# A change to a kernel

A Trainium2 kernel in raw Bass. Each change is traced through the code before it is run; then its result is given, and at the end why.

## The inputs

From the reference program:

~~~python
D_MODEL = 1024
BATCH = 1
SEQ = 1024
DEPTH = 2
DEC_BATCH = 8
DEC_SEQ = 4
PAST_LEN = 512
PAGE_SIZE = 128
HEAD_DIM = 128
N_MIXERS = 2
DIL_GROUPS = ((128, 1), (512, 4), (2048, 16))
N_GROUPS = len(DIL_GROUPS)
HEADS_PER_GROUP = 4
N_HEADS_A = N_GROUPS * HEADS_PER_GROUP
WIDTH_A_QKV = N_HEADS_A * HEAD_DIM
WIDTH_A_OUT = HEADS_PER_GROUP * HEAD_DIM
N_MEM = 256
MEM_HEADS = 4
WIDTH_MEM = MEM_HEADS * HEAD_DIM
N_HEADS_B = 8
WIDTH_B = N_HEADS_B * HEAD_DIM
CONV_W = 4
CHUNK = 64
BRANCH_A = WIDTH_A_OUT + WIDTH_MEM
BRANCH_B = WIDTH_B + WIDTH_MEM
IN_A = 3 * WIDTH_A_QKV + WIDTH_MEM + BRANCH_A
IN_B = 3 * WIDTH_B + 2 * N_HEADS_B + WIDTH_MEM + BRANCH_B
N_LAYERS_A = (DEPTH + 1) // 2
N_LAYERS_B = DEPTH // 2
N_BUCKETS = 32
MAX_EXACT = N_BUCKETS // 2
MAX_DIST = 2048
EPS = 1e-6
NEG = -1e30
SCALE = HEAD_DIM ** -0.5
kernel_name = 'dilated_swa_gated_delta_hybrid_step'
_drawn_inputs = setup_inputs
def setup_inputs(seed: int = 0) -> dict:
    key = jax.random.key(seed)
    ks = iter(jax.random.split(key, 32))
    def nrm(shape, scale):
        return jax.random.normal(next(ks), shape, jnp.float32) * scale
    def win(g):
        return (N_LAYERS_A, DEC_BATCH, min(DIL_GROUPS[g][0], PAST_LEN), HEADS_PER_GROUP, HEAD_DIM)
    mem_shape = (DEPTH, DEC_BATCH, N_MEM, MEM_HEADS, HEAD_DIM)
    dt = jnp.exp(jax.random.uniform(next(ks), (N_LAYERS_B, N_HEADS_B), jnp.float32,
                                    math.log(1e-3), math.log(1e-1)))
    return {
        'x_prompt': nrm((BATCH, SEQ, D_MODEL), 1.0),
        'x_sample': nrm((DEC_BATCH, DEC_SEQ, D_MODEL), 1.0),
        'cache_win_k0': nrm(win(0), 1.0),
        'cache_win_v0': nrm(win(0), 1.0),
        'cache_win_k1': nrm(win(1), 1.0),
        'cache_win_v1': nrm(win(1), 1.0),
        'cache_win_k2': nrm(win(2), 1.0),
        'cache_win_v2': nrm(win(2), 1.0),
        'state_conv': nrm((N_LAYERS_B, DEC_BATCH, CONV_W - 1, 3 * WIDTH_B), 1.0),
        'state_delta': nrm((N_LAYERS_B, DEC_BATCH, N_HEADS_B, HEAD_DIM, HEAD_DIM), 0.1),
        'cache_mem_k': nrm(mem_shape, 1.0),
        'cache_mem_v': nrm(mem_shape, 1.0),
        'mem_prompt': nrm((BATCH, N_MEM, D_MODEL), 1.0),
        'norm_w': 1.0 + nrm((DEPTH, D_MODEL), 0.02),
        'final_norm_w': 1.0 + nrm((D_MODEL,), 0.02),
        'rel_bias': nrm((N_BUCKETS, N_HEADS_A), 0.5),
        'w_in_a': nrm((N_LAYERS_A, D_MODEL, IN_A), D_MODEL ** -0.5),
        'w_out_a': nrm((N_LAYERS_A, BRANCH_A, D_MODEL), BRANCH_A ** -0.5),
        'w_in_b': nrm((N_LAYERS_B, D_MODEL, IN_B), D_MODEL ** -0.5),
        'conv_w': nrm((N_LAYERS_B, CONV_W, 3 * WIDTH_B), CONV_W ** -0.5),
        'a_log': jnp.log(jax.random.uniform(next(ks), (N_LAYERS_B, N_HEADS_B), jnp.float32, 1.0, 16.0)),
        'dt_bias': jnp.log(jnp.expm1(dt)),
        'o_norm_w': 1.0 + nrm((N_LAYERS_B, HEAD_DIM), 0.02),
        'w_out_b': nrm((N_LAYERS_B, BRANCH_B, D_MODEL), BRANCH_B ** -0.5),
        'w_mem_kv': nrm((DEPTH, D_MODEL, 2 * WIDTH_MEM), D_MODEL ** -0.5),
    }
def setup_inputs(seed=0):
    import zlib
    import numpy as np
    out = dict(_drawn_inputs(seed))
    spreads = {}
    factors = {}
    for name, (base, spread) in spreads.items():
        noise = np.random.default_rng([zlib.crc32(name.encode()), seed]).standard_normal(out[name].shape)
        drawn = base * np.exp(spread * noise) if base else spread * noise
        out[name] = jnp.asarray(drawn.astype(out[name].dtype))
    for name, factor in factors.items():
        out[name] = (out[name] * factor).astype(out[name].dtype)
    return out
~~~

## The kernel

This version passes the check below. Parts that the changes do not touch are left out, as marked.

~~~python
import math
from contextlib import ExitStack
import numpy as np
import concourse.bass as bass
from concourse import mybir
from concourse.alu_op_type import AluOpType as ALU
F32 = mybir.dt.float32
ACT = mybir.ActivationFunctionType
AX = mybir.AxisListType.X
P = 128
D = 1024
KD = D // P
SEQ = 1024
NT = SEQ // P
NB, DT = 8, 4
NS = NB * DT
TOK = SEQ + NS
E = 128
H = 4
GROUPS = ((128, 1), (512, 4), (2048, 16))
PAST = 512
# ... lines 22 to 33 left out
RING = 4
# ... lines 35 to 38 left out
    half = NBUCKET // 2
# ... lines 40 to 45 left out
def shape_constants():
# ... lines 47 to 61 left out
    new = [one_hot(t - tn, tn <= t), one_hot(0 * (t - tn), tn == t), one_hot(0 * (t - tn), tn == t)]
# ... lines 63 to 86 left out
class Chain:
    def __init__(self, nc, eng, name):
        self.eng, self.sem, self.n = eng, nc.alloc_semaphore(name), 0
# ... lines 90 to 93 left out
class Ring:
    def __init__(self, nc, tile, block_of):
        self.slots, self.block_of, self.begun = tile, block_of, 0
        self.loaded = [nc.alloc_semaphore(f"weights_loaded{i}") for i in range(RING)]
        self.used = nc.alloc_semaphore("weights_used")
    def load(self, sp, end):
        for b in range(self.begun, end):
            after(sp, self.used, b - RING + 1)
            sp.dma_start(self.slots[:, b % RING, :, :],
                         self.block_of(b).rearrange("(k p) c -> p k c", p=P)).then_inc(self.loaded[b % RING], 16)
        self.begun = max(self.begun, end)
    def wait(self, pe, b):
        pe.wait_ge(self.loaded[b % RING], 16 * (b // RING + 1))
def build(nc, ins, outs):
# ... lines 108 to 119 left out
    sb = nc.alloc_sbuf_tensor("arena", [P, size], F32)
    at = [0]
    def take(*shape, rows=P):
        n = int(np.prod(shape))
        v = sb[0:rows, at[0]:at[0] + n]
        at[0] += n
        assert at[0] <= size, at
        if len(shape) == 2:
            v = v.rearrange("p (a b) -> p a b", b=shape[1])
        elif len(shape) == 3:
            v = v.rearrange("p (a b c) -> p a b c", b=shape[1], c=shape[2])
        return v
    mats = take(NMATS, P)
    mat = lambda m: mats[:, m, :]
    ident = mat(M_ID)
    hT_at = at[0]
    hT = take(KD, TOK)
    brT = take(12, TOK)
    NMB = 8
    B0 = NMB
    NSTAGE = 4 * H
    BM = B0 + 3 * NSTAGE
    B1 = BM + NMB
# ... lines 143 to 169 left out
    ring = Ring(nc, take(RING, KD, P), weight_block)
# ... lines 171 to 174 left out
    qs, ks, vs = take(3, P), take(3, P), take(3, P)
    qms = take(P)
# ... lines 177 to 181 left out
    rbase = at[0]
# ... lines 183 to 187 left out
    w_out_in = [nc.alloc_semaphore(f"w_out_in{l}") for l in range(2)]
    w_out_late = nc.alloc_semaphore("w_out_late")
    phase_sems = []
    def sem(name):
        phase_sems.append(nc.alloc_semaphore(name))
        return phase_sems[-1]
# ... lines 194 to 197 left out
    at[0] = rbase
# ... lines 199 to 214 left out
    WO_EARLY = (0, 1, 2, 7)
    const_in, tab_in, mats_in = (nc.alloc_semaphore(n) for n in ("const_in", "tab_in", "mats_in"))
# ... lines 217 to 237 left out
    at[0] = rbase
    xs, wb, junk = take(NT + 3, D), take(D), take(D)
# ... lines 240 to 247 left out
    x_in = [sem(f"in_x_loaded{n}") for n in range(NT + 3)]
    (eps_set, id_in, w_in, sq, root, normed, tr, ev_a, ev_v, mem_ev, mem_tr, mem_tev, rel_in, rel_set, tab_mm) = (
        sem(f"in_{n}") for n in ("eps_set", "ident", "w_in", "sq", "root", "normed", "tr", "ev_a", "ev_v", "mem_read",
                                 "mem_turned", "mem_turned_read", "rel_in", "rel_set", "table_mm"))
    tab_row, tab_out = nc.alloc_semaphore("table_row"), nc.alloc_semaphore("table_out")
    tab_copied, b2_set = nc.alloc_semaphore("table_copied"), nc.alloc_semaphore("b2_set")
# ... lines 254 to 263 left out
    def tables_in(pool):
# ... lines 265 to 267 left out
        for h in range(H):
            pool.dma_start(bias_s[h * NS:(h + 1) * NS].rearrange("p g c -> p (g c)"),
                           sampb[h].unsqueeze(0).to_broadcast([NB, DT, 6 * P])).then_inc(tab_in, 16)
# ... lines 271 to 278 left out
    with nc.Block() as block:
        @block.sync
        def _(sp):
            def x_load(n):
                sp.dma_start(xs[0:rows_in(n), n], load_in(n)).then_inc(x_in[n], 16)
# ... lines 284 to 288 left out
            sp.dma_start(wb, norm_w[0].unsqueeze(0).to_broadcast([P, D])).then_inc(w_in, 16)
# ... lines 290 to 310 left out
        def _(pe):
# ... lines 312 to 341 left out
            def mem_block(b):
# ... lines 343 to 345 left out
                ring.wait(pe, b)
# ... lines 347 to 350 left out
                i.then_inc(ring.used, 1)
# ... lines 352 to 363 left out
        def _(act):
            def rooted(n):
                r = rows_in(n)
                act.wait_ge(x_in[n], 16)
                nc.scalar.activation(junk[0:r], xs[0:r, n], ACT.Square, accum_out=stat[0:r, n:n + 1]).then_inc(sq, 1)
                act.wait_ge(sq, n + 1)
                nc.scalar.activation(stat[0:r, 16 + n:17 + n], stat[0:r, n:n + 1], ACT.Sqrt,
                                     scale=1.0 / D, bias=epsc[0:r]).then_inc(root, 1)
            act.wait_ge(eps_set, 1)
            for kind, n in FRONT:
# ... lines 374 to 381 left out
                elif kind == "block":
                    if n < 2:
                        rooted(n)
                    act.wait_ge(ring.used, n + 1)
# ... lines 386 to 390 left out
        def _(dve):
            own = Chain(nc, dve, "in_dve")
            def norm(n):
# ... lines 394 to 398 left out
                nc.vector.scalar_tensor_tensor(out=xs[0:r, n], in0=xs[0:r, n], scalar=stat[0:r, 32 + n:33 + n],
                                               in1=wb[0:r], op0=ALU.mult, op1=ALU.mult).then_inc(normed, 1)
# ... lines 401 to 425 left out
            mem_turned(NMB - 1)
        @block.gpsimd
# ... lines 428 to 433 stand in the diff
        if g != 1:
            return v[:, u * P:(u + 1) * P]
# ... lines 436 to 439 left out
    m1_ev, m1_tr, m1_tev = (sem(f"mem1_{n}") for n in ("read", "turned", "turned_read"))
    (pj_done, pj_read, sc_done, sc_read, mx_done, p_done, p_norm, t_done, t_read, pv_done, o_read,
     og_out, og_in, comb_w, comb_e, comb_o) = (sem(n) for n in (
# ... lines 443 to 445 left out
    kv_out = stored["kv"]
# ... lines 447 to 456 left out
    with nc.Block() as block:
        @block.sync
        def _(sp):
            ring.load(sp, B0 + 6)
            for s in range(NSTAGE):
# ... lines 462 to 479 left out
                if g in (1, 2):
# ... lines 481 to 491 left out
                    after(sp, comb_o, h)
                    sp.dma_start(og[g][:, :, :], part[g - 1].rearrange("(n p) c -> p n c", p=P)).then_inc(og_in, 16)
                if s == NSTAGE - 2:
# ... lines 495 to 501 stand in the diff
        def _(pe):
            def piece(s, j, ks=range(KD)):
                i, part_ = j // 3, j % 3
                b = 3 * s + i
                if ks[0] == 0:
                    if part_ == 0:
                        ring.wait(pe, B0 + b)
                    after(pe, pj_read, 3 * b + part_ - 2)
                for k in ks:
                    m = nc.tensor.matmul(bank[part_][:, 0:PART], ring.slots[:, (B0 + b) % RING, k, :],
                                         part_in(k, part_), start=k == 0, stop=k == KD - 1)
                if ks[-1] == KD - 1:
                    m.then_inc(pj_done if part_ < 2 else ring.used, 1)
# ... lines 515 to 518 left out
            def mem_block(b):
                ring.wait(pe, BM + b)
# ... lines 521 to 524 left out
                m.then_inc(ring.used, 1)
# ... lines 526 to 577 left out
            for s in range(NSTAGE):
# ... lines 579 to 606 left out
                if g == 3:
                    pe.wait_ge(comb_o, h + 1)
# ... lines 609 to 611 left out
        def _(act):
            def piece(s, j):
# ... lines 614 to 622 left out
                else:
                    act.wait_ge(ring.used, B0 + b + 1)
# ... lines 625 to 652 left out
            for s in range(NSTAGE):
# ... lines 654 to 656 left out
                for u in range(8):
# ... lines 658 to 666 left out
                    else:
                        act.wait_ge(ring.used, BM + u + 1)
# ... lines 669 to 673 left out
        def _(dve):
# ... lines 675 to 678 left out
            def top(s, u):
# ... lines 680 to 689 left out
                i.then_inc(sc_read, 1)
                dve.wait_ge(sc_read, x + 1)
# ... lines 692 to 738 left out
            for s in range(NSTAGE):
# ... lines 740 to 773 left out
                if g == 3:
                    for t in range(4):
                        e = EBASE[3] + 56 * h + 8 + t
                        dve.wait_ge(t_done, e + 1)
                        nc.vector.tensor_tensor(brT[:, h, t * 256:(t + 1) * 256], tB[e % 2][:, 0:256],
                                                qkv[:, s % 2, 1, t * 256:(t + 1) * 256], ALU.mult).then_inc(t_read, 1)
        @block.gpsimd
        def _(pool):
            own = Chain(nc, pool, "pool_a")
            tables_in(pool)
# ... lines 784 to 789 stand in the diff
                own(nc.gpsimd.tensor_tensor(ocomb[:, :, :], og[0][:, :, 0:E], w(0), ALU.mult))
                own(nc.gpsimd.tensor_tensor(og[1][:, :, 0:E], og[1][:, :, 0:E], w(1), ALU.mult))
# ... lines 792 to 853 stand in the diff
    wba = upper[:, 0:256].rearrange("p (k c) -> p k c", c=32)
# ... lines 855 to 868 stand in the diff
        return Z[a][g][:, b if ts is None else b * DT + ts, h * NS:(h + 1) * NS]
    rows = lambda n: P if n < NT else NS
    BY0, BT0, BK0, BS, BV = 0, 2, 4, 6, 7
# ... lines 872 to 877 stand in the diff
    (w_in, yd, ya, sq, root, nm, tr, eva, evv, spd, spr) = (sem(f"wa_{n}") for n in (
        "norm_w_in", "y_done", "y_added", "squared", "root", "normed", "x_turned", "read_act", "read_dve",
# ... lines 880 to 885 stand in the diff
        return u if 0 <= u < NUNIT else None
    def event(t, phase):
        u = t - BEGIN - phase
        return u // 16 - 1 if u >= 16 and u % 16 == 0 and u // 16 <= NT - 1 else None
    SQ_AT, NM_AT, TURN_AT, EV_AT = 1, 2, 6, 8
# ... lines 891 to 914 stand in the diff
            sp.dma_start(crow, state_conv[0].rearrange("b w c -> (b w) c")).then_inc(gate_in, 16)
            sp.dma_start(wba[:, :, 0:16], w_in_b[0][:, 3 * WB:3 * WB + 2 * HB].rearrange("(k p) c -> p k c", p=P)
                         ).then_inc(gate_in, 16)
# ... lines 918 to 921 left out
            sp.wait_ge(vd, NTL[0] + NTL[1])
            ring.load(sp, B1 + RING)
        @block.gpsimd
        def _(pool):
            def x_load(n):
                if n >= 2:
                    pool.wait_ge(nm, n - 1)
                    pool.wait_ge(xout, 16 * (n - 1))
                pool.dma_start(xs[0:rows(n), n % 2], x0_of(n)).then_inc(ldx[n % 2], 16)
# ... lines 931 to 945 stand in the diff
                    m = dsts[g].shape[2]
                    for h in range(H):
                        pool.dma_start(dsts[g][0, :, m - DT:m, h, :], src[g][h * NS:(h + 1) * NS, :]).then_inc(outd, 16)
# ... lines 949 to 953 left out
        def _(pe):
            def turn_bank(name):
                w = turns[name]
                after(pe, krd[w % 2], w // 2)
                return bank[BK0 + w % 2]
            def scores(a, i):
# ... lines 960 to 967 stand in the diff
                    x = nc.tensor.matmul(bank[BS][h * NS:(h + 1) * NS, g * P:(g + 1) * P], own_rows(a, i, h),
                                         kT[:, w % 2, h * P:(h + 1) * P],
                                         start=i == in_set[a][g][0], stop=i == in_set[a][g][-1])
                x.then_inc(std, 1)
            def turn_probs(a):
                pe.wait_ge(sn, a + 1)
                for part_ in range(2 - a):
                    o = turn_bank(("probs", a, part_))
                    n = 4 if not part_ and not a else 2
# ... lines 977 to 986 stand in the diff
                    if not a:
# ... lines 988 to 994 stand in the diff
                kind, a, i = steps[t]
                if kind == "new":
                    o = turn_bank(("new", 0, i))
                    for g in range(3):
                        x = nc.tensor.transpose(o[:, g * P:(g + 1) * P], (ks, vs)[i][:, g, :], ident)
                    x.then_inc(ktd, 1)
                    if i:
                        for g in range(3):
                            x = nc.tensor.matmul(bank[BV][:, g * P:(g + 1) * P], qs[:, g, :], ks[:, g, :],
                                                 start=True, stop=True)
# ... lines 1005 to 1014 stand in the diff
                elif kind == "val":
                    values(a, i)
            def sums_turned(a):
                pe.wait_ge(oc, a + 1)
                nc.tensor.transpose(turn_bank(("sum", a, 0))[:, 0:P], osum, ident).then_inc(ktd, 1)
            def x_turned(n):
# ... lines 1021 to 1024 left out
                for k in range(KD):
                    i = nc.tensor.transpose(bank[BT0 + k // 4][:, (k % 4) * r:(k % 4 + 1) * r],
                                            xo[0:r, n % 2, k * P:(k + 1) * P], ident[0:r, 0:r])
                    if k % 4 == 3:
                        i.then_inc(tr, 1)
            def out_unit(t):
                if event(t, TURN_AT) is not None:
# ... lines 1032 to 1045 stand in the diff
            while t < LAST:
                paired = t + 1 < LAST and kind_at(t) in ("key", "val") and kind_at(t + 1) == kind_at(t)
                both = (t, t + 1) if paired else (t,)
                for x in both:
                    if x < len(steps):
# ... lines 1051 to 1053 left out
                for x in both:
                    if kind_at(x) == "key":
                        scores(*steps[x][1:])
                    elif kind_at(x) == "sum":
# ... lines 1058 to 1075 left out
        def _(act):
            def squared(n):
# ... lines 1078 to 1081 left out
                nc.scalar.activation(junk[0:r], xs[0:r, n % 2], ACT.Square, accum_out=stat[0:r, n:n + 1]).then_inc(sq, 1)
                act.wait_ge(sq, n + 1)
                nc.scalar.activation(stat[0:r, 16 + n:17 + n], stat[0:r, n:n + 1], ACT.Sqrt,
# ... lines 1085 to 1090 stand in the diff
            for t in range(LAST):
                s = steps[t] if t < len(steps) else None
                if s and s[0] == "key" and turns[s] % 2 == 0:
                    w, j = turns[s], nth[s[1:]]
                    act.wait_ge(ktd, w + 1)
# ... lines 1096 to 1108 left out
            for half in range(2):
                act.wait_ge(spd, half + 1)
                nc.scalar.copy(junk[:, half * 512:(half + 1) * 512], bank[BY0 + half][:, :]).then_inc(spr, 1)
# ... lines 1112 to 1115 left out
        def _(dve):
            own = Chain(nc, dve, "wa_dve")
            def add(n, half):
# ... lines 1119 to 1124 left out
                nc.vector.tensor_tensor(xs[0:r, n % 2, c], y[0:r, :], xs[0:r, n % 2, c], ALU.add).then_inc(ya, 1)
            def normed(n):
# ... lines 1127 to 1131 left out
                    dve.wait_ge(mem_out, 64)
                after(dve, tr, 2 * (n - 1))
                nc.vector.scalar_tensor_tensor(out=xo[0:r, n % 2], in0=xs[0:r, n % 2], scalar=stat[0:r, 32 + n:33 + n],
# ... lines 1135 to 1140 stand in the diff
            def row_max(a):
                last = nth[(a, NTL[a] - 1)]
                dve.wait_ge(std, last + 1)
                v = lambda b: b[:, 0:SETS[a][2] * P].rearrange("p (g c) -> p g c", c=P)
# ... lines 1145 to 1159 left out
            def probs_spread(a):
                for part_ in range(2 - a):
                    w = turns[("probs", a, part_)]
                    b = bank[BK0 + w % 2]
                    dve.wait_ge(ktd, w + 1)
                    n = 4 if not part_ and not a else 2
                    for k in range(n):
                        src = b[:, k * P:(k + 1) * P]
                        x = 4 * part_ + k
                        if a:
                            nc.vector.tensor_copy(spread(1, x), gathered(1, x, src)).then_inc(ptv, 1)
# ... lines 1171 to 1174 left out
                        else:
                            nc.vector.tensor_copy(spread(0, x // 2), gathered(0, x // 2, src)).then_inc(ptv, 1)
                    dve.wait_ge(ptv, (4, 6)[part_] if not a else 8)
                    nc.vector.tensor_copy(sm_[:, a, 3:4], epsc).then_inc(krd[w % 2], 1)
            def sums(a):
                w = turns[("sum", a, 0)]
                dve.wait_ge(vd, nth[(a, NTL[a] - 1)] + 1)
                if a:
                    dve.wait_ge(ktd, turns[("sum", 0, 0)] + 1)
                nc.vector.tensor_copy(osum, bank[BS if a else BV][:, 0:P]).then_inc(oc, 1)
            def sample_out(a):
                w = turns[("sum", a, 0)]
                dve.wait_ge(ktd, w + 1)
# ... lines 1188 to 1194 stand in the diff
                    w = turns[s]
                    dve.wait_ge(ktd, w + 1)
                    for g in range(3):
# ... lines 1198 to 1201 left out
                elif s and s[0] == "key" and turns[s] % 2:
                    w, j = turns[s], nth[s[1:]]
                    dve.wait_ge(ktd, w + 1)
# ... lines 1205 to 1232 left out
    at[0] = rbase
# ... lines 1234 to 1247 left out
    S = take(2, P)
# ... lines 1249 to 1260 left out
    flat = lambda v: v.rearrange("p a b -> p (a b)")
# ... lines 1262 to 1269 left out
    gpd, gpr, gmm, gev, ge, gm2, cmm, cvi = (sem(f"gate_{n}") for n in (
# ... lines 1271 to 1274 left out
    NG_ = 2 * HB
# ... lines 1276 to 1312 left out
    (pd, pr_, wk, rd_act, rd_dve, cvd, sild, sqd, hdv, hda, exd, mt0, onm, sqo, fac, tails, sqrt_o, cstep, xzero,
     cvs) = (
        sem(f"b_{n}") for n in (
# ... lines 1316 to 1341 left out
    slots = [[(1, 2)] * 4 + [(1, 1)] * 12] * (NG_ - 3) + [[(1, 2)] * 4 + [(0, 0), (0, 0), (0, 1)] * 4]
# ... lines 1343 to 1348 left out
    def units_at(G, s, half=None):
# ... lines 1350 to 1357 left out
    with nc.Block() as block:
# ... lines 1359 to 1375 left out
        def _(pe):
            def unit(h, j, k):
                i, part_ = PIECES[j] if h < HB else (j // 3, j % 3)
                b = 3 * h + i
                if k == 0:
                    if part_ == 0:
                        ring.wait(pe, B1 + b)
# ... lines 1383 to 1385 left out
                if k == KD - 1:
                    m.then_inc(pd if part_ < 2 else ring.used, 1)
# ... lines 1388 to 1862 left out
        def _(pool):
# ... lines 1864 to 1867 left out
            def samples(h, i):
                b = i * HB + h
                xs = xpad_s[:, i, :].rearrange("p (b w) -> p b w", w=7)
# ... lines 1871 to 1882 left out
                if h + 1 < HB:
                    prefix(h + 1, i)
                    pool.wait_ge(own.sem, own.n)
# ... lines 1886 to 1926 left out
    at[0] = rbase
# ... lines 1928 to 1933 left out
    offset = lambda n: rbase + n
# ... lines 1935 to 1937 left out
    (p2, pr2d, sc2, scr2, mx2, ex2, nm2, tn2, tr2, pv2, or2, zo2, nct, ncr) = (sem(f"m_{n}") for n in (
# ... lines 1939 to 1946 left out
    with nc.Block() as block:
        @block.sync
        def _(sp):
            def w_load(ks):
                for k in ks:
                    sp.dma_start(wo_b(k), w_out_b[0][k * P:(k + 1) * P]).then_inc(w_out_in[1], 16)
# ... lines 1953 to 1965 left out
        def _(pe):
            def piece(j):
                b, part_ = j // 3, j % 3
                if part_ == 0:
                    ring.wait(pe, B2 + b)
# ... lines 1971 to 1974 left out
                m.then_inc(p2 if part_ < 2 else ring.used, 1)
# ... lines 1976 to 2018 left out
        def _(act):
            def piece(j):
# ... lines 2021 to 2024 left out
                else:
                    act.wait_ge(ring.used, B2 + b + 1)
# ... lines 2027 to 2096 left out
        def _(pool):
            for s in range(H):
                for i in range(2):
                    pool.wait_ge(pr2d, 3 * (M_AT[(s, 2 + i)] + 1) - IN_B)
                    v = brT[:, 2 * s + i, 0:SEQ]
                    nc.gpsimd.tensor_tensor(v, v, zo[:, s % 2, i, 0:SEQ], ALU.mult).then_inc(zo2, 1)
# ... lines 2103 to 2109 stand in the diff
    at[0] = rbase + 3 * TOK
    vex = take(2, 4, P)
    at[0] = rbase + 4 * TOK
    Zd_words = [take(16 * P) for _ in range(2)]
    stq = take(3, 4, P)
    assert at[0] <= WO_B[6]
    at[0] = mkT_at + 3 * 1024
    sq = take(2, 256)
    kdec_s, vb_s = take(2, P), take(2, P)
    assert at[0] <= qs_at
    at[0] = ZM[0] + TOK
    MTs = take(2, P)
    sw, sm_ = take(2, 10), take(4)
    at[0] = hT_at
    xs, wb, junk = take(2, D), take(D), take(D)
# ... lines 2125 to 2127 left out
    kc = ring_words[:, 0:NC * 512].rearrange("p (n c) -> p n c", c=512)
# ... lines 2129 to 2134 left out
    NK = 2 * NB
    steps = [("ss", 0), ("kv", 0), ("kk", 0)] + [("key", i) for i in range(3)] + [("rows", 0)]
# ... lines 2137 to 2143 left out
    turns = {}
# ... lines 2145 to 2155 left out
    ldc = [sem(f"wb_cache_loaded{i}") for i in range(NC)]
    krd = [sem(f"wb_turn_read{i}") for i in range(2)]
    ldx = [sem(f"wb_x_loaded{i}") for i in range(2)]
    ld3 = [sem(f"wb_states_in{i}") for i in range(3)]
    (zz, zd, qz, qd, ktd, std, ssr, smx, sexp, sn, ptv, vd, oc, ob) = (
        sem(f"wb_{n}") for n in ("zeroed", "deltas_zeroed", "queries_spread", "deltas_spread", "turned", "scores", "scores_read", "max",
                                 "exp", "softmax", "probs_spread", "values", "sums_copied", "sample_out"))
    (w_in, yd, ya, sq_x, root, nm, spd, spr) = (sem(f"wb_{n}") for n in (
        "norm_w_in", "y_done", "y_added", "squared", "root", "normed", "sample_parts", "sample_parts_read"))
    (dsq, dpe, ddv, dac, du, dks, dsu, dsv, dvx) = (sem(f"d_{n}") for n in (
# ... lines 2166 to 2169 left out
    def spread(v):
        return bass.AP(v.tensor, v.offset, [v.ap[0]] + [[P + DT, NB], [NS, H], [1, DT]])
    def gathered(x):
        return x.rearrange("p (h b t) -> p b h t", h=H, t=DT)
# ... lines 2174 to 2179 left out
    with nc.Block() as block:
        @block.sync
        def _(sp):
            def key_load(n):
                kv, i = n // NK, n % NK
                b, c = i % NB, i // NB
                if n >= NC:
                    m = n - NC
                    if m < NK:
                        sp.wait_ge(ktd, turns[("key", m)] + 1)
                    else:
                        sp.wait_ge(vd, m - NK + 1)
                sp.dma_start(kc[:, n % NC, :], mem_sources((cmk, cmv)[kv], 1)[c][0](b)).then_inc(ldc[n % NC], 16)
# ... lines 2193 to 2205 left out
            for n in range(NC):
                key_load(n)
                if n == 1:
                    sp.dma_start(wo_b(NB2 - 1), w_out_b[0][(NB2 - 1) * P:NB2 * P]).then_inc(w_out_late, 16)
# ... lines 2210 to 2225 left out
        def _(pool):
            def x_load(o):
                if o >= 2:
                    pool.wait_ge(yo[o % 2], 16 * (o // 2))
                pool.dma_start(xs[0:rows(o), o % 2], x1_of(tile_of[o])).then_inc(ldx[o % 2], 16)
            def store(o):
# ... lines 2232 to 2234 left out
                pool.dma_start(dst, xs[0:rows(o), o % 2]).then_inc(yo[o % 2], 16)
            pool.dma_start(wb, final_w.unsqueeze(0).to_broadcast([P, D])).then_inc(w_in, 16)
            x_load(0)
            x_load(1)
            for v in Zm:
                nc.gpsimd.memset(v, 0.0).then_inc(zz, 1)
            pool.wait_ge(zz, 2)
            for g in range(2):
                nc.gpsimd.tensor_copy(spread(Zm[g]), gathered(qms)).then_inc(qz, 1)
            pool.wait_ge(zd, 2)
            for i in range(2):
                for t in range(2):
                    nc.gpsimd.tensor_copy(spread(Zd[i][t]), gathered(tl(sd[:, 1 - i, :], t))).then_inc(qd, 1)
# ... lines 2248 to 2254 left out
        def _(pe):
# ... lines 2256 to 2259 left out
            def scores(i):
# ... lines 2261 to 2263 left out
                if i % NB == 0:
                    pe.wait_ge(qz, g + 1)
# ... lines 2266 to 2270 left out
            def key(i):
                pe.wait_ge(ldc[i % NC], 16 * (i // NC + 1))
# ... lines 2273 to 2275 left out
                x.then_inc(ktd, 1)
                if i:
                    scores(i - 1)
            def value(i):
                j = NK + i
                pe.wait_ge(ldc[j % NC], 16 * (j // NC + 1))
# ... lines 2282 to 2286 left out
                x.then_inc(vd, 1)
# ... lines 2288 to 2300 left out
            def delta_step(kind):
                if kind == "ss":
# ... lines 2303 to 2308 left out
                    m.then_inc(ktd, 1)
# ... lines 2310 to 2412 left out
                        nc.tensor.transpose(turn_bank(("sum", 0))[:, 0:P], osum, ident).then_inc(ktd, 1)
# ... lines 2414 to 2657 left out
~~~

## The check

Each version is built for the chip and then run in the instruction-level simulator with its race detector on. The run must end, and the outputs must be finite and agree with the reference within bounds. A version can fail by a data race, a semaphore race, a deadlock, NaN or inf, wrong values, a read of memory that it has not written, or a refusal by the build. The simulator fills memory that was never written with NaN and refuses most reads of bytes that still belong to an earlier tile.

## Change 1, to the kernel above

~~~diff
--- before.py
+++ after.py
@@ -428,6 +428,81 @@
         def _(pool):
             tables_out(pool)
     phase_over()
+    def win_sources(c0, c1, c2):
+        flat = lambda a: (lambda b: a[0, b].rearrange("t h e -> t (h e)"))
+        f0, f1, f2 = flat(c0), flat(c1), flat(c2)
+        tiles = [(f0, 0, None)]
+        for t in range(DT):
+            tiles.append((lambda b, t=t: f1(b)[t:PAST - 3 + t:4], 1, t))
+        tiles.append((lambda b: f2(b).rearrange("(c r) e -> r c e", r=16)[0:DT], 2, None))
+        return tiles
+    def mem_sources(c, l):
+        return [(lambda b, k=k: c[l, b, k * P:(k + 1) * P].rearrange("t h e -> t (h e)"), k, None) for k in range(2)]
+    def x0_of(n):
+        return x_prompt[0, n * P:(n + 1) * P] if n < NT else x_sample.rearrange("b t d -> (b t) d")
+    NC, NPRE = 11, 16
+    BEGIN = 8
+    SETS = ((win_sources(ck0, ck1, ck2), win_sources(cv0, cv1, cv2), 3), (mem_sources(cmk, 0), mem_sources(cmv, 0), 2))
+    tiles = [[(b, c) for g in range(nset) for b in range(NB) for c in range(len(kc_)) if kc_[c][1] == g]
+             for kc_, _, nset in SETS]
+    NTL = [len(t) for t in tiles]
+    in_set = [[[i for i, (_, c) in enumerate(tiles[a]) if SETS[a][0][c][1] == g] for g in range(SETS[a][2])]
+              for a in range(2)]
+    steps = [("new", 0, 0), ("new", 0, 1)]
+    steps += [("key", a, i) for a in range(2) for i in range(NTL[a])]
+    steps += [("probs", 0, 0)] + [("val", 0, i) for i in range(NTL[0])] + [("val", 1, i) for i in range(NTL[1])]
+    steps.insert(steps.index(("val", 0, 8)), ("probs", 1, 0))
+    steps.insert(steps.index(("val", 1, 3)), ("sum", 0, 0))
+    step_at = {s: t for t, s in enumerate(steps)}
+    turns = {}
+    for s in steps + [("sum", 1, 0)]:
+        if s[0] in ("new", "key", "sum"):
+            turns[s] = len(turns)
+        elif s[0] == "probs":
+            for part_ in range(2 - s[1]):
+                turns[("probs", s[1], part_)] = len(turns)
+    order = [(a, i) for a in range(2) for i in range(NTL[a])]
+    nth = {x: n for n, x in enumerate(order)}
+    loads = [(a, i, kv) for kv in range(2) for a, i in order]
+    hT_words = sb[:, hT_at:hT_at + KD * TOK]
+    ring_words = ring.slots.rearrange("p a b c -> p (a b c)")
+    ldp = [nc.alloc_semaphore(f"cache_ready{n}") for n in range(NPRE)]
+    homes = [ring_words[:, 512 * i:512 * (i + 1)] for i in range(7)]
+    homes += [hT[:, 2 * i:2 * i + 2, 768:1024] for i in range(NC - 7)]
+    home_of, last_in, nth_in = {}, {}, {}
+    for n in range(NPRE, len(loads)):
+        a, i, kv = loads[n]
+        whole = SETS[a][0][tiles[a][i][1]][1] == 2
+        x = min(range(7 if whole else NC), key=lambda x: last_in.get(x, (-1, x)))
+        home_of[n] = x, last_in.get(x, (None, x))[0], nth_in.get(x, 0) + 1
+        last_in[x], nth_in[x] = (n, x), nth_in.get(x, 0) + 1
+    def home(n):
+        return hT_words[:, 512 * n:512 * (n + 1)] if n < NPRE else homes[home_of[n][0]]
+    def tile_cols(n, h):
+        v = home(n)
+        return v[:, h * P:(h + 1) * P] if len(v.shape) == 2 else v[:, h // 2, h % 2 * P:(h % 2 + 1) * P]
+    def cache_source(n):
+        a, i, kv = loads[n]
+        b, c = tiles[a][i]
+        v = SETS[a][kv][c][0](b)
+        if len(home(n).shape) == 2:
+            return v
+        return v.rearrange("r (a c) -> r a c", a=2)
+    q_of = [lambda g: qs[:, g, :], lambda g: qms]
+    single = [[SETS[a][0][tiles[a][m[0]][1]][2] is not None for m in in_set[a]] for a in range(2)]
+    Z_at = rbase + 10240
+    Z_small = [sb[:, Z_at + i * NB * P:Z_at + (i + 1) * NB * P].rearrange("p (n c) -> p n c", c=P) for i in range(2)]
+    Z_mem = sb[:, Z_at + 2 * NB * P:Z_at + 4 * NB * P].rearrange("p (n c) -> p n c", c=P)
+    upper = brT[:, 8:12, :].rearrange("p a b -> p (a b)")
+    Z_wide = upper[:, 0:NS * P].rearrange("p (n c) -> p n c", c=P)
+    Z = [[Z_small[0], Z_wide, Z_small[1]], [Z_mem[:, 0:NB, :], Z_mem[:, NB:2 * NB, :]]]
+    def spread(a, g):
+        v = Z[a][g]
+        own_cols = [[P + 1, NS], [NS, H]] if single[a][g] else [[P + DT, NB], [NS, H], [1, DT]]
+        return bass.AP(v.tensor, v.offset, [v.ap[0]] + own_cols)
+    def gathered(a, g, x):
+        x = x.rearrange("p (h b t) -> p b h t", h=H, t=DT)
+        return x if not single[a][g] else bass.AP(x.tensor, x.offset, [x.ap[0], [1, NS], [NS, H]])
     ENT = (14, 14, 16, 12)
     EBASE = (0, 14, 28, 44, 56)
     def permuted(v, g, u):
@@ -495,7 +570,11 @@
                     sp.wait_ge(kv_out, 16 * 8 * H)
                     for k in WO_EARLY:
                         sp.dma_start(wo_a[:, k, :], w_out_a[0][k * P:(k + 1) * P]).then_inc(w_out_in[0], 16)
-            ring.load(sp, B1)
+            sp.wait_ge(ring.used, BM)
+            for b in range(RING):
+                for n in range(4 * b, 4 * b + 4):
+                    sp.dma_start(home(n), cache_source(n)).then_inc(ldp[n], 16)
+                ring.load(sp, BM + RING + b + 1)
             sp.wait_ge(m1_tev, 8)
             mem_rows_out(sp, 1)
         @block.tensor
@@ -784,6 +863,12 @@
             for h in range(H):
                 copy_cache(pool, *((ck1, sk1, 512, DT), (cv1, sv1, 512, DT), (ck0, sk0, 128, DT),
                                    (cv0, sv0, 128, DT))[h])
+                if h == H - 1:
+                    pool.wait_ge(sc_read, 8 * (NSTAGE - 1))
+                    for v in Z_small:
+                        own(nc.gpsimd.memset(v, 0.0))
+                    for g in (0, 2):
+                        own(nc.gpsimd.tensor_copy(spread(0, g), gathered(0, g, q_of[0](g))))
                 pool.wait_ge(comb_w, 2 * h + 2)
                 after(pool, t_read, EBASE[4] * h)
                 w = lambda g: wcomb[:, 2, g * NT:(g + 1) * NT].unsqueeze(2).to_broadcast([P, NT, E])
@@ -792,62 +877,24 @@
                 own(nc.gpsimd.tensor_tensor(og[2][:, :, 0:E], og[2][:, :, 0:E], w(2), ALU.mult))
                 own(nc.gpsimd.tensor_tensor(ocomb[:, :, :], ocomb[:, :, :], og[1][:, :, 0:E], ALU.add))
                 nc.gpsimd.tensor_tensor(ocomb[:, :, :], ocomb[:, :, :], og[2][:, :, 0:E], ALU.add).then_inc(comb_o, 1)
+            pool.wait_ge(comb_o, H)
+            nc.gpsimd.memset(Z_wide, 0.0)
     phase_over()
-    def win_sources(c0, c1, c2):
-        flat = lambda a: (lambda b: a[0, b].rearrange("t h e -> t (h e)"))
-        f0, f1, f2 = flat(c0), flat(c1), flat(c2)
-        tiles = [(f0, 0, None)]
-        for t in range(DT):
-            tiles.append((lambda b, t=t: f1(b)[t:PAST - 3 + t:4], 1, t))
-        tiles.append((lambda b: f2(b).rearrange("(c r) e -> r c e", r=16)[0:DT], 2, None))
-        return tiles
-    def mem_sources(c, l):
-        return [(lambda b, k=k: c[l, b, k * P:(k + 1) * P].rearrange("t h e -> t (h e)"), k, None) for k in range(2)]
-    def x0_of(n):
-        return x_prompt[0, n * P:(n + 1) * P] if n < NT else x_sample.rearrange("b t d -> (b t) d")
-    NC = 7
-    BEGIN = 8
-    SETS = ((win_sources(ck0, ck1, ck2), win_sources(cv0, cv1, cv2), 3), (mem_sources(cmk, 0), mem_sources(cmv, 0), 2))
-    tiles = [[(b, c) for g in range(nset) for b in range(NB) for c in range(len(kc_)) if kc_[c][1] == g]
-             for kc_, _, nset in SETS]
-    NTL = [len(t) for t in tiles]
-    in_set = [[[i for i, (_, c) in enumerate(tiles[a]) if SETS[a][0][c][1] == g] for g in range(SETS[a][2])]
-              for a in range(2)]
-    single = [[SETS[a][0][tiles[a][m[0]][1]][2] is not None for m in in_set[a]] for a in range(2)]
-    steps = [("new", 0, 0), ("new", 0, 1)]
-    steps += [("key", a, i) for a in range(2) for i in range(NTL[a])]
-    steps += [("probs", 0, 0)] + [("val", 0, i) for i in range(NTL[0])] + [("val", 1, i) for i in range(NTL[1])]
-    steps.insert(steps.index(("val", 0, 8)), ("probs", 1, 0))
-    steps.insert(steps.index(("val", 1, 3)), ("sum", 0, 0))
-    step_at = {s: t for t, s in enumerate(steps)}
-    turns = {}
-    for s in steps + [("sum", 1, 0)]:
-        if s[0] in ("new", "key", "sum"):
-            turns[s] = len(turns)
-        elif s[0] == "probs":
-            for part_ in range(2 - s[1]):
-                turns[("probs", s[1], part_)] = len(turns)
-    order = [(a, i) for a in range(2) for i in range(NTL[a])]
-    nth = {x: n for n, x in enumerate(order)}
     SMAX, SNORM = {("key", 1, 1): 0, ("val", 0, 1): 1}, {("key", 1, 5): 0, ("val", 0, 5): 1}
     SEXP = {("key", 1, 3): 0, ("val", 0, 3): 1}
     wo = wo_a
     at[0] = rbase + 8 * D
-    Z_small = take(NB, P), take(NB, P)
-    Z_mem = take(2 * NB, P)
+    xs = take(2, D)
+    assert at[0] == Z_at
+    at[0] = Z_at + 4 * NB * P
     new_2 = take(2, P)
     sm_ = take(2, 4)
-    xs, wb, junk, xo = take(2, D), take(D), take(D), take(2, D)
-    ring_words = ring.slots.rearrange("p a b c -> p (a b c)")
-    kc = ring_words[:, 0:NC * 512].rearrange("p (n c) -> p n c", c=512)
-    new_4 = ring_words[:, NC * 512:NC * 512 + 4 * P].rearrange("p (n c) -> p n c", c=P)
+    wb, junk, xo = take(D), take(D), take(2, D)
+    new_4 = ring_words[:, 7 * 512:7 * 512 + 4 * P].rearrange("p (n c) -> p n c", c=P)
     kn = [new_4[:, 0, :], new_4[:, 1, :], new_2[:, 0, :]]
     vn = [new_4[:, 2, :], new_4[:, 3, :], new_2[:, 1, :]]
     pn = kn
-    upper = brT[:, 8:12, :].rearrange("p a b -> p (a b)")
-    Z_wide = upper[:, 0:NS * P].rearrange("p (n c) -> p n c", c=P)
     osum = upper[:, NS * P:NS * P + P]
-    Z = [[Z_small[0], Z_wide, Z_small[1]], [Z_mem[:, 0:NB, :], Z_mem[:, NB:2 * NB, :]]]
     kT = mkT[:, 0:H, :].rearrange("p a b -> p (a b)").rearrange("p (n c) -> p n c", c=512)
     S_rows = mv[:, 0:2, :].rearrange("p a b -> p (a b)")
     S_a = [S_rows[:, 0:6 * P].rearrange("p (n c) -> p n c", c=P), S_rows[:, 6 * P:8 * P].rearrange("p (n c) -> p n c", c=P)]
@@ -855,14 +902,6 @@
     ad = upper[:, 256:272].rearrange("p (a c) -> p a c", a=2)
     wrow = upper[0:96, 384:384 + P]
     crow = upper[0:24, 512:512 + 3 * WB]
-    q_of = [lambda g: qs[:, g, :], lambda g: qms]
-    def spread(a, g):
-        v = Z[a][g]
-        own_cols = [[P + 1, NS], [NS, H]] if single[a][g] else [[P + DT, NB], [NS, H], [1, DT]]
-        return bass.AP(v.tensor, v.offset, [v.ap[0]] + own_cols)
-    def gathered(a, g, x):
-        x = x.rearrange("p (h b t) -> p b h t", h=H, t=DT)
-        return x if not single[a][g] else bass.AP(x.tensor, x.offset, [x.ap[0], [1, NS], [NS, H]])
     def own_rows(a, i, h):
         b, c = tiles[a][i]
         _, g, ts = SETS[a][0][c]
@@ -872,6 +911,8 @@
     ldc = [sem(f"wa_cache_loaded{i}") for i in range(NC)]
     krd = [sem(f"wa_turn_read{i}") for i in range(2)]
     ldx = [sem(f"wa_x_loaded{i}") for i in range(2)]
+    wlate = [sem(f"wa_weights_in{i}") for i in range(4)]
+    WORDER = list(WO_EARLY) + [k for k in range(8) if k not in WO_EARLY]
     (zz, qz, ktd, nsd, nev, std, ssr, smx, sexp, sn, ptv, vd, oc, ob) = (
         sem(f"wa_{n}") for n in ("zeroed", "queries_spread", "turned", "new_scores", "new_read", "scores", "scores_read",
                                  "max", "exp", "softmax", "probs_spread", "values", "sums_copied", "sample_out"))
@@ -880,6 +921,7 @@
         "sample_parts", "sample_parts_read"))
     outd, xout = stored["new_rows"], stored["x1"]
     NUNIT = 16 * NT
+    LAST_SPLIT = 1 + max(nth[loads[n][:2]] for n in home_of if home_of[n][0] >= 7 and loads[n][2])
     LAST = BEGIN + NUNIT
     def unit_at(t):
         u = t - BEGIN
@@ -891,24 +933,20 @@
     with nc.Block() as block:
         @block.sync
         def _(sp):
-            loads = [(a, i, kv) for kv in range(2) for a, i in order]
             def load(n):
-                a, i, kv = loads[n]
-                b, c = tiles[a][i]
-                if n >= NC:
-                    pa, pi, pkv = loads[n - NC]
+                x, last, _ = home_of[n]
+                if last is not None:
+                    pa, pi, pkv = loads[last]
                     if pkv == 0:
                         sp.wait_ge(ktd, turns[("key", pa, pi)] + 1)
                     else:
                         sp.wait_ge(vd, nth[(pa, pi)] + 1)
-                sp.dma_start(kc[:, n % NC, :], SETS[a][kv][c][0](b)).then_inc(ldc[n % NC], 16)
-            late = [k for k in range(8) if k not in WO_EARLY]
-            for n in range(NC):
-                load(n)
-                if n < len(late):
-                    k = late[n]
-                    sp.dma_start(wo[:, k, :], w_out_a[0][k * P:(k + 1) * P]).then_inc(w_out_in[0], 16)
-            for n in range(NC, len(loads)):
+                elif x >= 7:
+                    sp.wait_ge(ktd, turns[("key", *order[NPRE - 1])] + 1)
+                sp.dma_start(home(n), cache_source(n)).then_inc(ldc[x], 16)
+            for i, k in enumerate(WORDER[4:]):
+                sp.dma_start(wo[:, k, :], w_out_a[0][k * P:(k + 1) * P]).then_inc(wlate[i], 16)
+            for n in range(NPRE, len(loads)):
                 load(n)
             sp.wait_ge(vd, NTL[0])
             sp.dma_start(wrow, conv_w[0].rearrange("w (b p) -> (w b) p", p=P)).then_inc(gate_in, 16)
@@ -931,15 +969,14 @@
             def store(n):
                 pool.wait_ge(ya, 2 * (n + 1))
                 pool.dma_start(x1[n * P:n * P + rows(n)], xs[0:rows(n), n % 2]).then_inc(xout, 16)
-            for v in (Z_small[0], Z_small[1], Z_mem):
-                nc.gpsimd.memset(v, 0.0).then_inc(zz, 1)
-            pool.wait_ge(zz, 4)
-            for a in range(2):
-                for g in range(SETS[a][2]):
-                    nc.gpsimd.tensor_copy(spread(a, g), gathered(a, g, q_of[a](g))).then_inc(qz, 1)
+            nc.gpsimd.tensor_copy(spread(0, 1), gathered(0, 1, q_of[0](1))).then_inc(qz, 1)
             pool.dma_start(wb, norm_w[1].unsqueeze(0).to_broadcast([P, D])).then_inc(w_in, 16)
             x_load(0)
             x_load(1)
+            nc.gpsimd.memset(Z_mem, 0.0).then_inc(zz, 1)
+            pool.wait_ge(zz, 1)
+            for g in range(2):
+                nc.gpsimd.tensor_copy(spread(1, g), gathered(1, g, q_of[1](g))).then_inc(qz, 1)
             pool.wait_ge(nev, 2)
             for src, dsts in ((kn, (sk0, sk1, sk2)), (vn, (sv0, sv1, sv2))):
                 for g in range(3):
@@ -960,8 +997,8 @@
                 w = turns[("key", a, i)]
                 g = SETS[a][0][tiles[a][i][1]][1]
                 pe.wait_ge(krd[w % 2], w // 2 + 1)
-                if i == in_set[a][g][0]:
-                    pe.wait_ge(qz, 3 * a + g + 1)
+                if i == in_set[a][g][0] and (a, g) != (0, 0):
+                    pe.wait_ge(qz, 1 if not a else 2 + g)
                 if (a, i) == (1, 0):
                     pe.wait_ge(ssr, 1)
                 for h in range(H):
@@ -977,10 +1014,15 @@
                     for k in range(n):
                         x = nc.tensor.transpose(o[:, k * P:(k + 1) * P], S_a[a][:, 4 * part_ + k, :], ident)
                     x.then_inc(ktd, 1)
+            def cache_in(n):
+                if n < NPRE:
+                    pe.wait_ge(ldp[n], 16)
+                else:
+                    pe.wait_ge(ldc[home_of[n][0]], 16 * home_of[n][2])
             def values(a, i):
                 b = bank[BS if a else BV]
                 j = NTL[0] + NTL[1] + nth[(a, i)]
-                pe.wait_ge(ldc[j % NC], 16 * (j // NC + 1))
+                cache_in(j)
                 if not i:
                     pe.wait_ge(ptv, (6, 8)[a])
                     pe.wait_ge(ssr, a + 1)
@@ -988,7 +1030,7 @@
                         for g in range(3):
                             nc.tensor.matmul(b[:, 0:P], pn[g], vn[g], start=g == 0, stop=False)
                 for h in range(H):
-                    x = nc.tensor.matmul(b[h * NS:(h + 1) * NS, 0:P], own_rows(a, i, h), kc[:, j % NC, h * P:(h + 1) * P],
+                    x = nc.tensor.matmul(b[h * NS:(h + 1) * NS, 0:P], own_rows(a, i, h), tile_cols(j, h),
                                          start=a == 1 and i == 0, stop=i == NTL[a] - 1)
                 x.then_inc(vd, 1)
             def sample_step(t):
@@ -1005,10 +1047,10 @@
                         x.then_inc(nsd, 1)
                 elif kind == "key":
                     j = nth[(a, i)]
-                    pe.wait_ge(ldc[j % NC], 16 * (j // NC + 1))
+                    cache_in(j)
                     o = turn_bank(("key", a, i))
                     for h in range(H):
-                        x = nc.tensor.transpose(o[:, h * P:(h + 1) * P], kc[:, j % NC, h * P:(h + 1) * P], ident)
+                        x = nc.tensor.transpose(o[:, h * P:(h + 1) * P], tile_cols(j, h), ident)
                     x.then_inc(ktd, 1)
                 elif kind == "probs":
                     turn_probs(a)
@@ -1032,14 +1074,17 @@
                     x_turned(event(t, TURN_AT))
                 u = unit_at(t)
                 if u is not None:
-                    n, half, k = u // 16, u // 8 % 2, u % 8
+                    n, half, j = u // 16, u // 8 % 2, u % 8
+                    k = WORDER[j]
                     if not u:
-                        pe.wait_ge(w_out_in[0], 16 * 8)
-                    if k == 0:
+                        pe.wait_ge(w_out_in[0], 16 * 4)
+                    if 4 <= u < 8:
+                        pe.wait_ge(wlate[u - 4], 16)
+                    if j == 0:
                         after(pe, ya, 2 * n + half - 1)
                     i = nc.tensor.matmul(bank[BY0 + half][:, :], brT[:, k, n * P:(n + 1) * P],
-                                         wo[:, k, half * 512:(half + 1) * 512], start=k == 0, stop=k == 7)
-                    if k == 7:
+                                         wo[:, k, half * 512:(half + 1) * 512], start=j == 0, stop=j == 7)
+                    if j == 7:
                         i.then_inc(yd, 1)
             kind_at = lambda t: steps[t][0] if t < len(steps) else None
             t = 0
@@ -1085,6 +1130,8 @@
                                      scale=1.0 / D, bias=epsc[0:r]).then_inc(root, 1)
             def evacuate(n):
                 act.wait_ge(tr, 2 * n + 1)
+                if n >= 6:
+                    act.wait_ge(vd, LAST_SPLIT)
                 r = rows(n)
                 nc.scalar.copy(hT[:, 0:4, tok_cols(n)], bank[BT0][:, 0:4 * r].rearrange("p (k r) -> p k r", r=r)
                                ).then_inc(eva, 1)
@@ -1135,6 +1182,8 @@
                                                in1=wb[0:r], op0=ALU.mult, op1=ALU.mult).then_inc(nm, 1)
             def evacuate(n):
                 dve.wait_ge(tr, 2 * n + 2)
+                if n >= 6:
+                    dve.wait_ge(vd, LAST_SPLIT)
                 r = rows(n)
                 nc.vector.tensor_copy(hT[:, 4:8, tok_cols(n)], bank[BT0 + 1][:, 0:4 * r]
                                       .rearrange("p (k r) -> p k r", r=r)).then_inc(evv, 1)
@@ -1188,7 +1237,6 @@
                 nc.vector.tensor_tensor(brT[:, H * a:H * a + H, SEQ:TOK],
                                         bank[BK0 + w % 2][:, 0:P].rearrange("p (h t) -> p h t", h=H),
                                         zs[:, H * a:H * a + H, :], ALU.mult).then_inc(ob, 1)
-            nc.vector.memset(Z_wide, 0.0).then_inc(zz, 1)
             for t in range(LAST):
                 s = steps[t] if t < len(steps) else None
                 if s and s[0] == "new":
@@ -2103,7 +2151,7 @@
     phase_over()
     def x1_of(n):
         return x1[n * P:min((n + 1) * P, TOK)]
-    NB2 = 12
+    NB2, NC = 12, 7
     at[0] = rbase + TOK
     snew = take(2, 4, P)
     assert at[0] <= rbase + 2 * TOK
~~~

### Trace

1. Hunks in order.
 - Tile lists, `steps`, `turns`, `Z`, `spread` and `gathered` move ahead of phase A, where `homes` is new. `NC` becomes 11, `NPRE` is 16, and 16 `ldp` semaphores are new.
 - Phase A sync: waits `ring.used` at BM, then issues 16 cache loads into `hT_words`, interleaved with ring loads.
 - Phase A pool: Z_small memset and two spreads at h=3; Z_wide memset at the end.
 - Layout of phase WA: xs, Z and the rest; `kc` is gone.
 - `wlate` and `WORDER`: the weight order changes.
 - Sync `load` uses `home_of`; pool uses new `zz`/`qz` counts.
 - PE: `qz` waits, `cache_in`, `tile_cols`, and units by `WORDER`.
 - ACT/DVE `evacuate` waits `vd` for n>=6; the DVE Z_wide memset goes.
 - The last phase sets `NC` back to 7.

2. Is hT dead when the prefetch lands? BM = 8+3*16 = 56. `m.then_inc(pj_done if part_ < 2 else ring.used, 1)` fires on the final part of each block, so `sp.wait_ge(ring.used, BM)` means every hT projection matmul has finished; the Trainium skill's tensor-engine page says matmuls complete in program order. The memory blocks come after BM, and their operand lines are left out. Prefetches end at word 16*512 = 8192 of 8*1056 = 8448, inside hT.

3. Can that wait block the ring? The first new `ring.load` ends at BM+5 and the fourth at BM+8 = B1, as before. Block BM+4 waits used>=BM+1, which PE supplies from blocks loaded earlier. The stage-loop loads are left out, but PE needs blocks through BM-1 in the stages, and the new ends assume BM+RING already begun. No printed line makes a cycle.

4. Space in WA: xs occupies rbase+8192..10240, and `assert at[0] == Z_at` holds. Z_small is 10240..12288, Z_mem 12288..14336. Then 256+8+1024+1024+2048 gives 18696, identical to the old total.

5. Pool in phase A, Z_small. Stage 15 is h=3, g=3. `pool.wait_ge(sc_read, 8 * (NSTAGE - 1))` is 120, i.e. all tops of stages 0..14. PE needs `comb_o` 4 only in stage 15, so no cycle with stage 14. What phase A keeps at rbase+10240..12288 is left out; a table used only by g<3 would be closed by this wait. Memset to spread: `own(...)` already separates dependent pool operations (ocomb written, then read), so it waits.

6. Is `qs` complete for g=0 and g=2 then? Head 3 of g=2 is projected for stage 14. Its scores need q and k evacuated, then PE, DVE and `sc_read`. The line that copies sample columns is left out; q is the first block of its stage, evacuated before k and v, so the chain very likely covers it.

7. Z_wide. The pool waits `comb_o` 4, then clears upper[0:4096]. Printed stage-15 writes go to brT[:, h], h<4, so no clash there. Does og or ocomb live in brT 8:12? The pool's reads of og are finished by comb_o. But PE reads ocomb after comb_o; were ocomb there, this would race. Its `take` is left out, so it stays an open risk. No increment is attached, but the phase boundary follows, and `spread(0, 1)` is written later by pool in the same partitions.

8. Query waits in WA. Increments: (0,1) gives qz 1, (1,0) gives 2, (1,1) gives 3. PE waits 1 for sets (0,1) and (0,2), and 2 and 3 for memory. Set (0,0) was spread before the boundary. Z_mem is cleared with `zz` 1 before its spreads. The removed `zz` 4 counted DVE's Z_wide clear, now in phase A. All match.

9. Homes. NTL = 8+32+8 = 48 and 16. Loads 16..26 take homes 0..10. Loads 40..47 (set 2, a three-dimensional source) may use only 0..6: 2,3,4,5,6,0,1,2. Then 48→7, 49→8. Values 104..111 take 3,4,5,6,0,1,2,3; 112→8, 115→7, 123→8, 126→7, 127→4. Each reuse waits for the previous tile's transpose (`ktd`) or value (`vd`), so one DMA at most is in flight per `ldc[x]`, and `16 * home_of[n][2]` starts at 16.

10. First split load, n=23 in home 7: do split columns overlap prefetched words? Chunk 7 columns 768..1023 are words 8160..8415, and prefetch 15 ends at 8191, so yes. `sp.wait_ge(ktd, turns[("key", *order[NPRE - 1])] + 1)` waits 17+1 = 18, after all 16 prefetches were transposed. Ring homes 0..6 end at word 3584; new_4 ends at 4096.

11. Shapes: a split source is [128,2,256]; head h reads block h//2, offset h%2*128, flat column h*128. The prefetched tiles are g0 (8) and g1 (8), each [128,512]. Partitions stay in dim 0, so DMA and PE operands are legal.

12. Early evacuations write hT columns 0..767 where prefetches lay. Tile 0 is turned at t = 8+16+6 = 30; key 15 is at t=17, and `tr` comes from PE after it. Closed. Later split loads use only columns 768..1023, disjoint from n<6.

13. Evacuation 6 against split values. Load 126 is value number 62, so LAST_SPLIT = 63. That is ("val",1,14) at step 131: keys 2..65, probs 66, values from 67, probs(1) 75, val(0,47) 115, sum 119, val(1,3) 120. ACT and DVE wait for it at t=128. Does PE need them between 128 and 131? Unit 120 needs ya 14, all adds through tile 6, which precede normed(6) at t=122. Steps 129..131 are values fed by sync, whose waits are on `vd` of earlier values (load 126 needs 52). Units 121..123 need nothing. PE reaches 131 and frees both, with no cycle. Tiles 7 and 8 come later still.

14. Weights. Four early loads make 64 = 16*4. k=3,4,5,6 arrive on `wlate[0..3]`, waited at u=4..7. start at j=0 and stop at j=7 keep one accumulation group per bank. Later tiles and the sample part follow on PE.

15. Names: `NC` is 7 again before the last phase's ring; uses between are left out. `ring_words` persists. Semaphores grow by 16+4+4 at the WA peak, and 11+2+2+4+14+11 = 44 are WA's own; whether phases give theirs back is not shown, since `phase_over` is left out. Hidden phase A names might rebind `order` or `tiles`; nothing printed does.

16. Weighing: the printed waits close the hT overlay, the homes, the query counts and the late evacuation. The riskiest new access is the phase-A clearing of Z_small and Z_wide over buffers whose layout is unseen, guarded by `sc_read` 120 and `comb_o` 4. The split homes rest on `vd` LAST_SPLIT. The forecast is a pass, with a data race as the alternative.

Verdict before the run: it passes the check (chance of passing: 70 in 100).

### Result

The version passed the check. It also gave the right result on a Trainium2 chip.

## Why change 1 passed

A near version failed with a data race:

~~~text
RaceCondition: Single-core race (core 0)
WRITE(arena) without proper synchronization with prior op READ(arena) which is PE instruction #3083, but this WRITE is only synchronized with PE instructions through #3076.
Prior Instruction I-7794 :  PE Matmult wait:S[wa_cache_loaded8]>=144 out=[dt.float32@bank6_set:[[512, 32], [1, 128]]] in=[dt.float32@arena_set+5184:[[52900, 128], [1, 128]], dt.float32@arena_set+47810:[[52900, 128], [1, 32]]] start_tensor_calc=False stop_tensor_calc=False tile_size=(128, 32) tile_position=(0, 0) 
[cut]
~~~

From that version to this one:

~~~diff
--- before.py
+++ after.py
@@ -922,4 +922,5 @@
     outd, xout = stored["new_rows"], stored["x1"]
     NUNIT = 16 * NT
+    LAST_SPLIT = 1 + max(nth[loads[n][:2]] for n in home_of if home_of[n][0] >= 7 and loads[n][2])
     LAST = BEGIN + NUNIT
     def unit_at(t):
@@ -1130,4 +1131,6 @@
             def evacuate(n):
                 act.wait_ge(tr, 2 * n + 1)
+                if n >= 6:
+                    act.wait_ge(vd, LAST_SPLIT)
                 r = rows(n)
                 nc.scalar.copy(hT[:, 0:4, tok_cols(n)], bank[BT0][:, 0:4 * r].rearrange("p (k r) -> p k r", r=r)
@@ -1180,4 +1183,6 @@
             def evacuate(n):
                 dve.wait_ge(tr, 2 * n + 2)
+                if n >= 6:
+                    dve.wait_ge(vd, LAST_SPLIT)
                 r = rows(n)
                 nc.vector.tensor_copy(hT[:, 4:8, tok_cols(n)], bank[BT0 + 1][:, 0:4 * r]
~~~

The riskiest access is the reuse of `hT` columns 768..1023 as cache homes 7..10 while later tiles of the new `hT` are written there. Tile 6 is turned at t = 8+112+6 = 126 and evacuated at t = 128. Split-home values are still to be read then: load 123 is `("val", 1, 11)` at step 128 and load 126 is `("val", 1, 14)` at step 131. The wait `act.wait_ge(tr, 2 * n + 1)` covers PE only through the first four transposes of tile 6, since `tr` rises at `k % 4 == 3`; DVE's wait for `2 * n + 2` covers all eight.

The near version had only that wait. Its message names a PE read that waits for `wa_cache_loaded8` >= 144. That is the ninth load of home 8, load 123, and offset 5184 fits head 0: `hT_at` 2304 plus 2*1056+768, if `NMATS` is 18. The message cuts off the writer; it is likely ACT's copy of tile 6, since home 8 lies in chunks 2 and 3 and ACT writes `hT[:, 0:4, ...]`. DVE's chunks 4..7 hold homes 9 and 10 in the same way.

Here `if n >= 6` adds a `vd` wait for `LAST_SPLIT` = 1+62 = 63, so every split value has been read. The rule comes from the message and from the Trainium skill's overview page: engines run in parallel and only a semaphore orders them.

The trace in hindsight. The forecast was right. Step 13 decided it: LAST_SPLIT 63, evacuation at t=128, last split value at step 131, and no cycle through `ya` 14. All of these recount.

Step 10 is false in one place: "n=23 in home 7" is tested with "Chunk 7 columns 768..1023". Home 7 is chunks 0 and 1, so its first words are 768..1023 and 1824..2079, inside prefetches 1, 3 and 4; chunk 7 belongs to home 10. The closing wait of 18 holds for all four homes.

Steps 2, 3, 5, 6, 7 and 15 rested partly on left-out lines: the memory blocks' operands, the stage-loop loads, phase A's layout, the sample query copy, `ocomb`'s place and `phase_over`. The simulator pass settles these doubts for the checker; the separate chip run gave the right result.

To carry over. When a dead buffer is lent out as cache slots and later refilled by other engines, check that each refill waits for the last read of the lent columns, not only for the event that produced its own input.
